# A change to a kernel

A Trainium2 kernel in Tile. Each change is traced through the code before it is run; then its result is given, and at the end why.

## The inputs

From the reference program:

~~~python
D_MODEL = 1024
BATCH = 1
SEQ = 1024
DEPTH = 1
D_MIX = D_MODEL
MLA_HEADS = 4
MLA_NOPE = 128
MLA_ROPE = 64
MLA_V = 128
MLA_WIDTH = MLA_HEADS * MLA_V
Q_LORA = 256
KV_LORA = 128
ROPE_THETA = 10000.0
Q_BLOCK = 128
RW_HEAD = 64
RW_WIDTH = D_MIX - MLA_WIDTH
RW_HEADS = RW_WIDTH // RW_HEAD
W_LORA = 64
A_LORA = 64
RW_GN_EPS = 64e-5
NORM_EPS = 1e-6
MLA_COLS = Q_LORA + KV_LORA + MLA_ROPE
RW_SHIFT_COLS = 3 * RW_WIDTH + W_LORA + A_LORA
GATE_COLS = D_MIX
D_IN = MLA_COLS + RW_SHIFT_COLS + GATE_COLS
kernel_name = 'hymba_mla_rwkv7_sandwich'
_first_inputs = setup_inputs
_narrow_inputs = setup_inputs
~~~

The reference program's inputs, by name, type and shape:

~~~text
x: float32 [1, 1024, 1024]
positions: int32 [1, 1024]
norm_pre_g: float32 [1, 1024]
w_in: float32 [1, 1024, 3136]
mla_q_norm_g: float32 [1, 256]
mla_w_uq: float32 [1, 256, 768]
mla_kv_norm_g: float32 [1, 128]
mla_w_ukv: float32 [1, 128, 1024]
rw_mu: float32 [1, 1664]
rw_w0: float32 [1, 512]
rw_w2: float32 [1, 64, 512]
rw_a0: float32 [1, 512]
rw_a2: float32 [1, 64, 512]
rw_k_k: float32 [1, 512]
rw_k_a: float32 [1, 512]
rw_r_k: float32 [1, 8, 64]
rw_ln_g: float32 [1, 512]
rw_ln_b: float32 [1, 512]
w_out: float32 [1, 1024, 1024]
norm_post_g: float32 [1, 1024]
~~~

## The kernel

This version passes the check below.

~~~python
import math
import concourse.bass as bass
import concourse.tile as tile
from concourse import mybir
F32 = mybir.dt.float32
F32R = mybir.dt.float32r
BF16 = mybir.dt.bfloat16
I32 = mybir.dt.int32
AF = mybir.ActivationFunctionType
ALU = mybir.AluOpType
AX = mybir.AxisListType
PSUM = bass.MemoryType.PSUM
DRAM = bass.MemoryType.DRAM
T = 1024
D = 1024
HALF = 512
CH = 64
NCH = HALF // CH
CO_R, CO_K, CO_V, CO_X, CO_Z = 448, 960, 1472, 1984, 2112
EPS = 1e-6
GN_EPS = 64e-5
LAM = math.exp(-0.5)
SCALE = 192 ** -0.5
V_MU_R, V_MU_K, V_MU_V, V_MU_X = 0, 4, 8, 12
V_W0, V_A0, V_KK, V_KA, V_RK, V_LG, V_LB = 13, 17, 21, 25, 29, 33, 37
V_PRE, V_QG, V_KVG = 41, 49, 51
NV = 52
C_ID, C_MA, C_CA, C_BO, C_CE, C_SC, C_IF = 0, 128, 256, 384, 512, 640, 1160
NC_ = 1192
TWO_PI_PARTS = (6.28125, 0.001934051513671875, 1.2552365660667419e-06, 1.5893254712295857e-08)
def hymba_layer(tc, x, pos, w_in, w_out, w_uq, w_ukv, vecs, w2, a2, consts, post_g, out, dbg=None):
    nc = tc.nc
    V, S, G, PE, SP = nc.vector, nc.scalar, nc.gpsimd, nc.tensor, nc.sync
    uid = [0]
    def alloc(pool, shape, tag, dt=F32, bufs=None):
        uid[0] += 1
        kw = {} if bufs is None else {"bufs": bufs}
        return pool.tile(list(shape), dt, tag=tag, name=f"{tag}_{uid[0]}", **kw)
    def bc(ap, shape):
        return ap.to_broadcast(list(shape))
    with tc.tile_pool(name="cst", bufs=1) as cp, \
            tc.tile_pool(name="dr", bufs=1, space=DRAM) as dp:
        cst = alloc(cp, (128, NC_), "cst")
        vec = alloc(cp, (128, NV), "vec")
        SP.dma_start(cst, consts)
        SP.dma_start(vec, vecs)
        ident = cst[:, C_ID:C_ID + 128]
        maskA = cst[:, C_MA:C_MA + 128]
        causal = cst[:, C_CA:C_CA + 128]
        bones = cst[:, C_BO:C_BO + 128]
        center = cst[:, C_CE:C_CE + 128]
        scmask = cst[:, C_SC:C_SC + 520]
        invf = cst[:, C_IF:C_IF + 32]
        epst = alloc(cp, (128, 2), "epst")
        V.memset(epst[:, 0:1], EPS)
        V.memset(epst[:, 1:2], GN_EPS)
        omm = alloc(cp, (128, 13), "omm")
        V.tensor_scalar(omm, vec[:, 0:13], -1.0, 1.0, ALU.mult, ALU.add)
        oka = alloc(cp, (128, 4), "oka")
        V.tensor_scalar(oka, vec[:, V_KA:V_KA + 4], -1.0, 1.0, ALU.mult, ALU.add)
        nkk = alloc(cp, (128, 4), "nkk")
        V.tensor_scalar(nkk, vec[:, V_KK:V_KK + 4], -1.0, 0.0, ALU.mult, ALU.add)
        plast = alloc(cp, (128, 13), "plast")
        V.memset(plast, 0.0)
        Sst = alloc(cp, (128, 4, 64), "Sst")
        V.memset(Sst, 0.0)
        zs = alloc(dp, (D, T), "zs")
        yrw = alloc(dp, (HALF, T), "yrw")
        cTd = alloc(dp, (2, 128, 3, HALF), "cTd")
        bvd = alloc(dp, (2, 4, 128, HALF), "bvd")
        krd = alloc(dp, (2, 128, 4, 64), "krd")
        phase1(tc, locals())
        phase2(tc, locals())
        if dbg:
            for k_, v_ in dbg.items():
                SP.dma_start(v_, locals()[k_])
def phase1(tc, E):
    nc = tc.nc
    V, S, G, PE, SP = nc.vector, nc.scalar, nc.gpsimd, nc.tensor, nc.sync
    alloc, bc = E["alloc"], E["bc"]
    vec, omm, oka, nkk, plast, Sst = (E[k] for k in ("vec", "omm", "oka", "nkk", "plast", "Sst"))
    ident, maskA, bones, center, scmask = (E[k] for k in ("ident", "maskA", "bones", "center", "scmask"))
    epst, x, w_in, w2, a2 = (E[k] for k in ("epst", "x", "w_in", "w2", "a2"))
    zs, yrw, cTd, krd, bvd = (E[k] for k in ("zs", "yrw", "cTd", "krd", "bvd"))
    with tc.tile_pool(name="p1", bufs=1) as P1, \
            tc.tile_pool(name="p1ps", bufs=2, space=PSUM) as PP:
        def pj(shape=(128, 512)):
            return alloc(PP, shape, "pj", bufs=4)
        def wk(shape=(128, 512)):
            return alloc(PP, shape, "wk", bufs=2)
        def chp(shape=(128, 512)):
            return alloc(PP, shape, "ch", bufs=2)
        def col(c):
            return vec[:, c:c + 1]
        lora = {}
        for nm, src in (("w", w2), ("a", a2)):
            wf = alloc(P1, (128, 512), "wf", bufs=3)
            SP.dma_start(wf[0:64], src)
            SP.dma_start(wf[64:128], src)
            wh = alloc(P1, (128, 512), f"l{nm}h", F32R)
            wl = alloc(P1, (128, 512), f"l{nm}l", F32R)
            G.tensor_scalar(wh, wf, 1.0, 1.0, ALU.mult, ALU.mult)
            G.tensor_tensor(wl, wf, wh.bitcast(F32), ALU.subtract)
            lora[nm] = (wh, wl)
        def stage_a(h):
            uH = alloc(P1, (128, 8, HALF), "uH", F32R)
            uL = alloc(P1, (128, 8, HALF), "uL", F32R)
            for pr in range(2):
                xs = []
                for q in range(2):
                    t = h * 4 + pr * 2 + q
                    xt = alloc(P1, (128, D), "wf", bufs=3)
                    SP.dma_start(xt, x[t * 128:(t + 1) * 128, :])
                    junk = alloc(P1, (128, D), "q", BF16, bufs=2)
                    ss = alloc(P1, (128, 1), "ss1", bufs=4)
                    S.activation(junk, xt, AF.Square, accum_out=ss)
                    sd = alloc(P1, (128, 1), "sd1", bufs=4)
                    S.activation(sd, ss, AF.Sqrt, bias=epst[:, 0:1], scale=1.0 / D)
                    rs = alloc(P1, (128, 1), "rs1", bufs=4)
                    V.reciprocal(rs, sd)
                    V.tensor_scalar_mul(xt, xt, rs)
                    xs.append(xt)
                for k2 in range(4):
                    ps = wk((128, 2, 256))
                    for kk in range(2):
                        kb = k2 * 2 + kk
                        for q in range(2):
                            PE.transpose(ps[:, kk, q * 128:(q + 1) * 128], xs[q][:, kb * 128:(kb + 1) * 128], ident)
                    for kk in range(2):
                        kb = k2 * 2 + kk
                        sl = slice(pr * 256, pr * 256 + 256)
                        S.activation(uH[:, kb, sl], ps[:, kk], AF.Copy, scale=col(V_PRE + kb))
                        V.scalar_tensor_tensor(uL[:, kb, sl], ps[:, kk], col(V_PRE + kb),
                                               uH[:, kb, sl].bitcast(F32), ALU.mult, ALU.subtract)
            return uH, uL
        def load_w(src, shape):
            wf = alloc(P1, shape, "wf", bufs=3)
            SP.dma_start(wf, src)
            wh = alloc(P1, shape, "wh", F32R, bufs=2)
            wl = alloc(P1, shape, "wl", F32R, bufs=2)
            G.tensor_scalar(wh, wf, 1.0, 1.0, ALU.mult, ALU.mult)
            G.tensor_tensor(wl, wf, wh.bitcast(F32), ALU.subtract)
            return wh, wl
        def proj(u, c0):
            uH, uL = u
            wh, wl = load_w(w_in[:, c0:c0 + 128].rearrange("(k p) n -> p k n", p=128), (128, 8, 128))
            ps = pj()
            n = 0
            for kb in range(8):
                for w_, u_ in ((wh, uH), (wh, uL), (wl, uH)):
                    PE.matmul(ps, w_[:, kb], u_[:, kb], start=(n == 0), stop=(n == 23))
                    n += 1
            return ps
        def shifted(ps, vi, tag, bufs):
            q = alloc(P1, (128, 512), "q", bufs=2)
            S.activation(q, ps, AF.Copy, scale=omm[:, vi:vi + 1])
            o = alloc(P1, (128, 512), tag, bufs=bufs)
            V.scalar_tensor_tensor(o[:, 1:512], ps[:, 0:511], col(vi), q[:, 1:512], ALU.mult, ALU.add)
            V.scalar_tensor_tensor(o[:, 0:1], plast[:, vi:vi + 1], col(vi), q[:, 0:1], ALU.mult, ALU.add)
            S.copy(plast[:, vi:vi + 1], ps[:, 511:512])
            return o
        def lora_in(h, u):
            px = shifted(proj(u, CO_X), V_MU_X, "v", 1)
            th = alloc(P1, (128, 512), "sq")
            S.activation(th[0:64], px[0:64], AF.Tanh)
            xw = alloc(P1, (128, 512), "xw", F32R)
            xa = alloc(P1, (128, 512), "xa", F32R)
            V.tensor_copy(xw[0:64], th[0:64])
            V.tensor_tensor(xw[64:128], th[0:64], xw[0:64].bitcast(F32), ALU.subtract)
            V.tensor_copy(xa[64:128], px[64:128])
            V.tensor_tensor(xa[0:64], px[64:128], xa[64:128].bitcast(F32), ALU.subtract)
            return xw, xa
        def lora_mm(nm, xx, cb):
            wh, wl = lora[nm]
            ps = pj()
            PE.matmul(ps, wh[:, cb * 128:(cb + 1) * 128], xx, start=True, stop=False)
            PE.matmul(ps, wl[:, cb * 128:(cb + 1) * 128], xx, start=False, stop=True)
            return ps
        def block_tiles():
            return dict(
                LS=alloc(P1, (128, NCH, 2, 128), "LS", bufs=3),
                SV=alloc(P1, (128, NCH, 2, 64), "SV", bufs=3),
                BK=alloc(P1, (128, NCH, 2, 64), "BK", bufs=3),
                AB=alloc(P1, (128, NCH, 128), "AB", bufs=3),
                TT=alloc(P1, (128, NCH, 64), "TT", bufs=3),
                Dg=alloc(P1, (128, NCH), "Dg", bufs=3),
            )
        def prep(h, u, xx, cb, bt):
            LS, SV, BK, AB, Dg = (bt[k] for k in ("LS", "SV", "BK", "AB", "Dg"))
            xw, xa = xx
            pw = lora_mm("w", xw, cb)
            sg = alloc(P1, (128, NCH, 65), "sg")
            G.memset(sg[:, :, 0:1], 0.0)
            S.activation(sg[:, :, 1:65], pw.rearrange("p (c t) -> p c t", t=64), AF.Sigmoid, bias=col(V_W0 + cb))
            pa = lora_mm("a", xa, cb)
            a = alloc(P1, (128, 512), "a")
            S.activation(a, pa, AF.Sigmoid, bias=col(V_A0 + cb))
            cs = alloc(P1, (128, NCH, 65), "cs")
            V.tensor_tensor_scan(cs.rearrange("p c t -> p (c t)"), scmask, sg.rearrange("p c t -> p (c t)"),
                                 0.0, ALU.mult, ALU.add)
            Ed = sg
            S.activation(Ed, cs, AF.Exp, scale=-LAM)
            Ei = cs[:, :, 1:65]
            S.activation(Ei, Ei, AF.Exp, scale=LAM)
            V.tensor_copy(Dg, Ed[:, :, 64])
            k = shifted(proj(u, CO_K + cb * 128), V_MU_K + cb, "k", 1)
            sq = alloc(P1, (128, 512), "sq")
            S.activation(sq, k, AF.Square, scale=col(V_KK + cb))
            pss = wk((128, 512))
            for c in range(NCH):
                for e in range(2):
                    r = slice(e * 64, e * 64 + 64)
                    PE.matmul(pss[r, c:c + 1], sq[r, c * 64:(c + 1) * 64], bones[r, e * 64:e * 64 + 1],
                              start=True, stop=True)
            rn = alloc(P1, (128, NCH), "rn", bufs=2)
            V.tensor_scalar_max(rn, pss[:, 0:NCH], 1e-24)
            V.reciprocal(rn, rn)
            rs = alloc(P1, (128, NCH, 2), "rs", bufs=2)
            G.memset(rs, 1.0)
            G.tensor_copy(rs[0:64, :, 0], rn[0:64])
            G.tensor_copy(rs[64:128, :, 1], rn[64:128])
            kf = alloc(P1, (128, 512), "kf")
            G.tensor_scalar(kf, a, col(V_KA + cb), oka[:, cb:cb + 1], ALU.mult, ALU.add)
            V.tensor_tensor(kf, k, kf, ALU.mult)
            aE = a
            V.tensor_tensor(aE.rearrange("p (c t) -> p c t", t=64), a.rearrange("p (c t) -> p c t", t=64), Ei, ALU.mult)
            pl = alloc(P1, (128, NCH, 3, 64), "pl")
            k3 = k.rearrange("p (c t) -> p c t", t=64)
            V.scalar_tensor_tensor(pl[:, :, 1], k3, nkk[:, cb:cb + 1], aE.rearrange("p (c t) -> p c t", t=64),
                                   ALU.mult, ALU.mult)
            kf3 = kf.rearrange("p (c t) -> p c t", t=64)
            V.tensor_tensor(pl[0:64, :, 2], kf3[0:64], Ei[0:64], ALU.mult)
            V.tensor_tensor(pl[64:128, :, 0], kf3[64:128], Ei[64:128], ALU.mult)
            for e in range(2):
                r = slice(e * 64, e * 64 + 64)
                V.scalar_tensor_tensor(LS[r, :, e, 0:64], k3[r], vec[r, V_KK + cb:V_KK + cb + 1], Ed[r, :, 0:64],
                                       ALU.mult, ALU.mult)
            rr = shifted(proj(u, CO_R + cb * 128), V_MU_R + cb, "r", 1)
            r3 = rr.rearrange("p (c t) -> p c t", t=64)
            for e in range(2):
                r = slice(e * 64, e * 64 + 64)
                V.tensor_tensor(LS[r, :, e, 64:128], r3[r], Ed[r, :, 1:65], ALU.mult)
            rk = alloc(P1, (128, 512), "sq")
            V.scalar_tensor_tensor(rk, rr, col(V_RK + cb), kf, ALU.mult, ALU.mult)
            v = shifted(proj(u, CO_V + cb * 128), V_MU_V + cb, "v", 1)
            pb = pj()
            PE.matmul(pb, bones, rk, start=True, stop=True)
            bv = alloc(P1, (128, 512), "st", bufs=3)
            V.tensor_tensor(bv, pb, v, ALU.mult)
            SP.dma_start(bvd[h, cb], bv)
            pv = wk((128, 4, 128))
            for w_ in range(4):
                PE.transpose(pv[:, w_], v[:, w_ * 128:(w_ + 1) * 128], ident)
            S.copy(SV[64:128, 0::2, 0, :], pv[0:64, :, 0:64])
            V.tensor_copy(SV[64:128, 1::2, 0, :], pv[64:128, :, 0:64])
            S.copy(SV[0:64, 0::2, 1, :], pv[0:64, :, 64:128])
            V.tensor_copy(SV[0:64, 1::2, 1, :], pv[64:128, :, 64:128])
            for c4 in range(0, NCH, 4):
                pX = wk((128, 4, 128))
                pY = wk((128, 4, 128))
                for ci in range(4):
                    c = c4 + ci
                    for e in range(2):
                        r = slice(e * 64, e * 64 + 64)
                        o = slice(64 - e * 64, 128 - e * 64)
                        PE.matmul(pX[r, ci], pl[r, c, 1], LS[r, c, e, :], start=True, stop=True)
                        PE.matmul(pY[o, ci], pl[r, c, 2 - 2 * e], LS[r, c, e, :], start=True, stop=True)
                for ci in range(4):
                    c = c4 + ci
                    V.scalar_tensor_tensor(AB[:, c], pX[:, ci], rn[:, c:c + 1], maskA, ALU.mult, ALU.mult)
                for e in range(2):
                    o = slice(64 - e * 64, 128 - e * 64)
                    V.tensor_tensor(LS[o, c4:c4 + 4, e, :], pY[o],
                                    bc(maskA[o].unsqueeze(1), (64, 4, 128)), ALU.mult)
            for e in range(2):
                r = slice(e * 64, e * 64 + 64)
                pB = wk((128, NCH, 64))
                for c in range(NCH):
                    PE.transpose(pB[:, c], pl[r, c, 1 - e:3 - e].rearrange("p a b -> p (a b)"), ident[r, r])
                V.tensor_tensor(BK[:, :, e], pB, bc(rs[:, :, e:e + 1], (128, NCH, 64)), ALU.mult)
        def inverse(h, g, bts):
            sa = alloc(E["dp"], (2, 2, 2, NCH, 32, 32), f"sa{h}{g}")
            sx = alloc(E["dp"], (2, 2, NCH, 32, 32), f"sx{h}{g}")
            st = alloc(E["dp"], (2, 2, 2, NCH, 32, 32), f"st{h}{g}")
            for l in range(2):
                G.memset(bts[l]["TT"], 0.0)
                for e in range(2):
                    for b in range(2):
                        p0 = e * 64 + b * 32
                        SP.dma_start(sa[l, e, b].rearrange("c j t -> j c t"),
                                     bts[l]["AB"][p0:p0 + 32, :, b * 32:b * 32 + 32])
            At = alloc(P1, (64, 32, 32), "At")
            SP.dma_start(At, sa.rearrange("l e b c j t -> (l e b c) j t"))
            X = alloc(P1, (64, 32, 32), "X")
            Xf = X.rearrange("p i c -> p (i c)")
            G.memset(X, 0.0)
            G.memset(Xf[:, 0::33], 1.0)
            for j in range(31):
                n, w = 31 - j, j + 1
                tmp = alloc(P1, (64, 256), "tmp", bufs=2)
                t3 = tmp[:, 0:n * w].rearrange("p (n w) -> p n w", w=w)
                V.tensor_tensor(t3, bc(At[:, j, j + 1:32].unsqueeze(2), (64, n, w)),
                                bc(X[:, j, 0:w].unsqueeze(1), (64, n, w)), ALU.mult)
                V.tensor_tensor(X[:, j + 1:32, 0:w], X[:, j + 1:32, 0:w], t3, ALU.add)
            Xt = At
            V.tensor_copy(Xt, X.rearrange("p i c -> p c i"))
            for l in range(2):
                for e in range(2):
                    r0 = (l * 2 + e) * 16
                    SP.dma_start(sx[l, e], X[r0:r0 + 8])
            SP.dma_start(st.rearrange("l e b c j t -> (l e b c) j t"), Xt)
            X1 = alloc(P1, (128, 2, NCH, 32), "X1")
            X2T = alloc(P1, (128, NCH, 32), "X2T")
            for l in range(2):
                for e in range(2):
                    p0 = e * 64
                    q = l * 2 + e
                    SP.dma_start(X1[p0:p0 + 32, l], sx[l, e].rearrange("c i j -> i c j"))
                    SP.dma_start(X2T[q * 32:q * 32 + 32], st[l, e, 1].rearrange("c j t -> j c t"))
                    for b in range(2):
                        SP.dma_start(bts[l]["TT"][p0 + b * 32:p0 + b * 32 + 32, :, b * 32:b * 32 + 32],
                                     st[l, e, b].rearrange("c j t -> j c t"))
            pF = chp((128, NCH, 32))
            for c in range(NCH):
                for l in range(2):
                    for e in range(2):
                        q = l * 2 + e
                        r = slice(e * 64, e * 64 + 32)
                        PE.matmul(pF[q * 32:q * 32 + 32, c], bts[l]["AB"][r, c, 32:64], X1[r, l, c], start=True, stop=True)
            F = alloc(P1, (128, NCH, 32), "F")
            V.tensor_copy(F, pF)
            for l in range(2):
                pG = chp((128, NCH, 32))
                for c in range(NCH):
                    for e in range(2):
                        q = slice((l * 2 + e) * 32, (l * 2 + e) * 32 + 32)
                        r = slice(e * 64, e * 64 + 32)
                        PE.matmul(pG[r, c], F[q, c], X2T[q, c], start=True, stop=True)
                V.tensor_copy(bts[l]["TT"][0:32, :, 32:64], pG[0:32])
                S.copy(bts[l]["TT"][64:96, :, 32:64], pG[64:96])
        def chain(h, g, bts):
            LS, SV, BK, AB, TT, Dg = ([bt[k] for bt in bts] for k in ("LS", "SV", "BK", "AB", "TT", "Dg"))
            YT = alloc(P1, (128, 2, HALF), "YT", bufs=1)
            ev = (slice(0, 64), slice(64, 128))
            le = [(l, e) for l in range(2) for e in range(2)]
            for l in range(2):
                G.tensor_copy(SV[l][0:64, 0, 0, :], Sst[0:64, 2 * g + l])
                G.tensor_copy(SV[l][64:128, 0, 1, :], Sst[64:128, 2 * g + l])
            for c in range(NCH):
                pR = chp((128, 2, 64))
                for l, e in le:
                    PE.matmul(pR[ev[e], l], LS[l][:, c, e, 0:64], SV[l][:, c, e], start=True, stop=True)
                pY = chp((128, 2, 64))
                for l, e in le:
                    PE.matmul(pY[ev[e], l], SV[l][:, c, e], LS[l][:, c, e, 64:128], start=(l == 0), stop=False,
                              skip_group_check=True)
                Rs = alloc(P1, (128, 2, 64), "Rs", bufs=2)
                V.tensor_copy(Rs, pR)
                SD = alloc(P1, (128, 2, 64), "SD", bufs=2)
                for l, e in le:
                    G.tensor_tensor(SD[ev[e], l], SV[l][ev[e], c, e, :], bc(Dg[l][ev[e], c:c + 1], (64, 64)), ALU.mult)
                pU = chp((128, 2, 64))
                for l, e in le:
                    PE.matmul(pU[ev[e], l], TT[l][ev[e], c], Rs[ev[e], l], start=True, stop=True)
                for l in range(2):
                    S.copy(SV[l][0:64, c, 0, :], pU[0:64, l])
                    V.tensor_copy(SV[l][64:128, c, 1, :], pU[64:128, l])
                pS = chp((128, 2, 64))
                for l, e in le:
                    PE.matmul(pS[ev[e], l], BK[l][:, c, e], SV[l][:, c, e], start=True, stop=True)
                for l, e in le:
                    PE.matmul(pY[ev[e], l], SV[l][ev[e], c, e], AB[l][ev[e], c, 64:128], start=False, stop=True,
                              skip_group_check=True)
                for l, e in le:
                    dst = SV[l][ev[e], c + 1, e, :] if c + 1 < NCH else Sst[ev[e], 2 * g + l]
                    V.scalar_tensor_tensor(dst, pS[ev[e], l], Dg[l][ev[e], c:c + 1], SD[ev[e], l], ALU.mult, ALU.add)
                S.copy(YT[:, :, c * 64:(c + 1) * 64], pY)
            for l in range(2):
                cb = 2 * g + l
                bv = alloc(P1, (128, 512), "bv")
                SP.dma_start(bv, bvd[h, cb])
                pc = chp()
                PE.matmul(pc, center, YT[:, l], start=True, stop=True)
                ysq = alloc(P1, (128, 512), "ysq")
                S.activation(ysq, pc, AF.Square)
                pvv = chp()
                PE.matmul(pvv, bones, ysq, start=True, stop=True)
                rstd = alloc(P1, (128, 512), "rstd")
                S.activation(rstd, pvv, AF.Ln, bias=epst[:, 1:2], scale=1.0 / 64)
                S.activation(rstd, rstd, AF.Exp, scale=-0.5)
                yn = alloc(P1, (128, 512), "st", bufs=3)
                V.tensor_tensor(yn, pc, rstd, ALU.mult)
                V.scalar_tensor_tensor(yn, yn, col(V_LG + cb), bv, ALU.mult, ALU.add)
                SP.dma_start(yrw[cb * 128:(cb + 1) * 128, h * HALF:(h + 1) * HALF], yn)
        def mla_in(h, u):
            uH, uL = u
            pss = [pj((128, 448)) for _ in range(3)] + [wk((128, 448))]
            for k2 in range(4):
                wh, wl = load_w(w_in[k2 * 256:(k2 + 1) * 256, 0:448].rearrange("(k p) n -> p k n", p=128), (128, 2, 448))
                for t in range(4):
                    tk = slice(t * 128, (t + 1) * 128)
                    for kk in range(2):
                        kb = k2 * 2 + kk
                        PE.matmul(pss[t], uH[:, kb, tk], wh[:, kk], start=(kb == 0), stop=False, skip_group_check=True)
                        PE.matmul(pss[t], uH[:, kb, tk], wl[:, kk], start=False, stop=False, skip_group_check=True)
                        PE.matmul(pss[t], uL[:, kb, tk], wh[:, kk], start=False, stop=(kb == 7), skip_group_check=True)
            for t in range(4):
                cq = alloc(P1, (128, 384), "cq", bufs=2)
                kr = alloc(P1, (128, 64), "kr", bufs=2)
                ss = alloc(P1, (128, 2), "mss", bufs=2)
                V.tensor_copy(cq, pss[t][:, 0:384])
                S.copy(kr, pss[t][:, 384:448])
                SP.dma_start(krd[h, :, t], kr)
                junk = alloc(P1, (128, 1024), "q", BF16, bufs=2)
                S.activation(junk[:, 0:256], cq[:, 0:256], AF.Square, accum_out=ss[:, 0:1])
                S.activation(junk[:, 256:384], cq[:, 256:384], AF.Square, accum_out=ss[:, 1:2])
                S.activation(ss[:, 0:1], ss[:, 0:1], AF.Sqrt, bias=epst[:, 0:1], scale=1.0 / 256)
                S.activation(ss[:, 1:2], ss[:, 1:2], AF.Sqrt, bias=epst[:, 0:1], scale=1.0 / 128)
                V.reciprocal(ss, ss)
                V.tensor_scalar_mul(cq[:, 0:256], cq[:, 0:256], ss[:, 0:1])
                V.tensor_scalar_mul(cq[:, 256:384], cq[:, 256:384], ss[:, 1:2])
                ps = wk((128, 3, 128))
                for b in range(3):
                    PE.transpose(ps[:, b], cq[:, b * 128:(b + 1) * 128], ident)
                cT = alloc(P1, (128, 3, 128), "st", bufs=3)
                V.tensor_tensor(cT, ps, bc(vec[:, V_QG:V_QG + 3].unsqueeze(2), (128, 3, 128)), ALU.mult)
                SP.dma_start(cTd[h, :, :, t * 128:(t + 1) * 128], cT)
        def zgate(h, u, b0, b1):
            for b in range(b0, b1):
                ps = proj(u, CO_Z + b * 128)
                zt = alloc(P1, (128, 512), "st", bufs=3)
                S.activation(zt, ps, AF.Silu)
                SP.dma_start(zs[b * 128:(b + 1) * 128, h * HALF:(h + 1) * HALF], zt)
        for h in range(2):
            u = stage_a(h)
            xx = lora_in(h, u)
            for g in range(2):
                bts = []
                for l in range(2):
                    bt = block_tiles()
                    prep(h, u, xx, 2 * g + l, bt)
                    bts.append(bt)
                inverse(h, g, bts)
                chain(h, g, bts)
            mla_in(h, u)
            zgate(h, u, 0, 8)
def phase2(tc, E):
    nc = tc.nc
    V, S, G, PE, SP = nc.vector, nc.scalar, nc.gpsimd, nc.tensor, nc.sync
    alloc, bc = E["alloc"], E["bc"]
    vec, epst, ident, causal, invf = (E[k] for k in ("vec", "epst", "ident", "causal", "invf"))
    x, pos, w_out, w_uq, w_ukv, post_g, out = (E[k] for k in ("x", "pos", "w_out", "w_uq", "w_ukv", "post_g", "out"))
    zs, yrw, cTd, krd = (E[k] for k in ("zs", "yrw", "cTd", "krd"))
    with tc.tile_pool(name="pw", bufs=1) as PW, \
            tc.tile_pool(name="p2ps", bufs=2, space=PSUM) as PP:
        yT = alloc(PW, (128, 4, T), "yT")
        woH = alloc(PW, (128, 8, D), "woH", F32R)
        woL = alloc(PW, (128, 8, D), "woL", F32R)
        def ps_s():
            return alloc(PP, (128, 1024), "ss", bufs=2)
        def wk(shape=(128, 512)):
            return alloc(PP, shape, "wk", bufs=2)
        def acc(shape=(128, 512)):
            return alloc(PP, shape, "acc", bufs=2)
        def split(dst_h, dst_l, src, eng_h=None, eng_l=None):
            if eng_h is S:
                S.copy(dst_h, src)
            else:
                G.tensor_scalar(dst_h, src, 1.0, 1.0, ALU.mult, ALU.mult)
            (eng_l or V).tensor_tensor(dst_l, src, dst_h.bitcast(F32), ALU.subtract)
        with tc.tile_pool(name="pa", bufs=1) as PA:
            cqH = alloc(PA, (128, 2, T), "cqH", F32R)
            cqL = alloc(PA, (128, 2, T), "cqL", F32R)
            ckH = alloc(PA, (128, T), "ckH", F32R)
            ckL = alloc(PA, (128, T), "ckL", F32R)
            uqH = alloc(PA, (128, 2, 768), "uqH", F32R)
            uqL = alloc(PA, (128, 2, 768), "uqL", F32R)
            ukH = alloc(PA, (128, 1024), "ukH", F32R)
            ukL = alloc(PA, (128, 1024), "ukL", F32R)
            krT = alloc(PA, (128, 2, T), "krT", F32R)
            qrT = alloc(PA, (128, 4, T), "qrT", F32R)
            with tc.tile_pool(name="ps", bufs=1) as P2:
                posi = alloc(P2, (128, 8), "posi", I32)
                SP.dma_start(posi, pos)
                posf = alloc(P2, (128, 8), "posf")
                V.tensor_copy(posf, posi)
                sh = (128, 8, 32)
                ang = alloc(P2, sh, "ang")
                for t in range(8):
                    V.tensor_scalar_mul(ang[:, t], invf, posf[:, t:t + 1])
                kq = alloc(P2, sh, "kq")
                MAGIC = 12582912.0
                V.tensor_scalar_mul(kq, ang, 1.0 / (2 * math.pi))
                V.tensor_scalar_add(kq, kq, MAGIC)
                V.tensor_scalar_add(kq, kq, -MAGIC)
                for part in TWO_PI_PARTS:
                    V.scalar_tensor_tensor(ang, kq, -part, ang, ALU.mult, ALU.add)
                sint = alloc(P2, sh, "sint")
                cost = alloc(P2, sh, "cost")
                def wrap(dst, src, off):
                    V.tensor_scalar_add(dst, src, off)
                    V.tensor_scalar(kq, dst, math.pi, -2 * math.pi, ALU.is_gt, ALU.mult)
                    V.tensor_tensor(dst, dst, kq, ALU.add)
                    V.tensor_scalar(kq, dst, -math.pi, 2 * math.pi, ALU.is_lt, ALU.mult)
                    V.tensor_tensor(dst, dst, kq, ALU.add)
                    V.tensor_scalar(dst, dst, 3.1415925, -3.1415925, ALU.min, ALU.max)
                    S.activation(dst, dst, AF.Sin)
                wrap(sint, ang, 0.0)
                wrap(cost, ang, math.pi / 2)
                for h in range(2):
                    ct = alloc(P2, (128, 3, HALF), "ct", bufs=1)
                    SP.dma_start(ct, cTd[h])
                    sl = slice(h * HALF, (h + 1) * HALF)
                    split(cqH[:, :, sl], cqL[:, :, sl], ct[:, 0:2], S)
                    split(ckH[:, sl], ckL[:, sl], ct[:, 2], S)
                wf = alloc(P2, (128, 2, 768), "wf", bufs=2)
                SP.dma_start(wf, w_uq.rearrange("(k p) n -> p k n", p=128))
                split(uqH, uqL, wf)
                wf = alloc(P2, (128, 1024), "wf", bufs=2)
                SP.dma_start(wf, w_ukv)
                split(ukH, ukL, wf)
                krt = alloc(P2, (128, 8, 64), "krt")
                for h in range(2):
                    SP.dma_start(krt[:, h * 4:h * 4 + 4], krd[h])
                def rope(dst, src, nh, cs, sn):
                    t1 = alloc(P2, (128, 256), "rt1")
                    t2 = alloc(P2, (128, 256), "rt2")
                    n = 1
                    for s_ in src[..., 0:32].shape[1:]:
                        n *= s_
                    shp = list(src.shape[1:-1]) + [32]
                    a1 = t1[:, 0:n].rearrange("p (a b) -> p a b", b=32)
                    a2_ = t2[:, 0:n].rearrange("p (a b) -> p a b", b=32)
                    V.tensor_tensor(a1, src[:, :, 0:32], cs, ALU.mult)
                    V.tensor_tensor(a2_, src[:, :, 32:64], sn, ALU.mult)
                    V.tensor_tensor(dst[:, :, 0:32], a1, a2_, ALU.subtract)
                    t3 = alloc(P2, (128, 256), "rt1")
                    t4 = alloc(P2, (128, 256), "rt2")
                    a3 = t3[:, 0:n].rearrange("p (a b) -> p a b", b=32)
                    a4 = t4[:, 0:n].rearrange("p (a b) -> p a b", b=32)
                    V.tensor_tensor(a3, src[:, :, 32:64], cs, ALU.mult)
                    V.tensor_tensor(a4, src[:, :, 0:32], sn, ALU.mult)
                    V.tensor_tensor(dst[:, :, 32:64], a3, a4, ALU.add)
                kro = alloc(P2, (128, 8, 64), "kro")
                rope(kro, krt, 8, cost, sint)
                kst = alloc(P2, (128, 2, 8, 2, 64), "kst")
                krr = alloc(P2, (128, 8, 64), "krr", F32R)
                S.copy(krr, kro)
                for d_ in range(2):
                    G.tensor_scalar(kst[:, 0, :, d_], krr.bitcast(F32), 1.0, 1.0, ALU.mult, ALU.mult)
                    V.tensor_tensor(kst[:, 1, :, d_], kro, krr.bitcast(F32), ALU.subtract)
                for p_ in range(2):
                    for t4 in range(2):
                        ps = wk()
                        for t in range(4):
                            PE.transpose(ps[:, t * 128:(t + 1) * 128],
                                         kst[:, p_, t4 * 4 + t].rearrange("p d c -> p (d c)"), ident)
                        S.copy(krT[:, p_, t4 * 512:(t4 + 1) * 512], ps)
                uqr_h = uqH.rearrange("p k (h c) -> p k h c", c=192)
                uqr_l = uqL.rearrange("p k (h c) -> p k h c", c=192)
                for t in range(8):
                    tk = slice(t * 128, (t + 1) * 128)
                    ps = acc((128, 4, 64))
                    n = 0
                    for kb in range(2):
                        for l_, r_ in ((cqH, uqr_h), (cqH, uqr_l), (cqL, uqr_h)):
                            PE.matmul(ps, l_[:, kb, tk], r_[:, kb, :, 128:192], start=(n == 0), stop=(n == 5))
                            n += 1
                    qo = alloc(P2, (128, 4, 64), "qo", bufs=2)
                    rope(qo, ps, 4, bc(cost[:, t].unsqueeze(1), (128, 4, 32)), bc(sint[:, t].unsqueeze(1), (128, 4, 32)))
                    qs = alloc(P2, (128, 4, 2, 64), "qs", bufs=2)
                    qrr = alloc(P2, (128, 4, 64), "qrr", F32R, bufs=2)
                    S.copy(qrr, qo)
                    G.tensor_scalar(qs[:, :, 0], qrr.bitcast(F32), 1.0, 1.0, ALU.mult, ALU.mult)
                    V.tensor_tensor(qs[:, :, 1], qo, qrr.bitcast(F32), ALU.subtract)
                    pt = wk((128, 4, 128))
                    for hd in range(4):
                        PE.transpose(pt[:, hd], qs[:, hd].rearrange("p d c -> p (d c)"), ident)
                    S.copy(qrT[:, :, tk], pt)
            with tc.tile_pool(name="ph", bufs=1) as P2:
                def head(hd):
                    qT = alloc(P2, (128, 2, T), "qT", F32R)
                    kT = alloc(P2, (128, 2, T), "kT", F32R)
                    vt = alloc(P2, (128, 2, 8, 128), "vt", F32R)
                    c0 = hd * 192
                    for t2 in range(2):
                        sl = slice(t2 * 512, (t2 + 1) * 512)
                        ps = acc()
                        n = 0
                        for kb in range(2):
                            for l_, r_ in ((uqH, cqH), (uqH, cqL), (uqL, cqH)):
                                PE.matmul(ps, l_[:, kb, c0:c0 + 128], r_[:, kb, sl], start=(n == 0), stop=(n == 5))
                                n += 1
                        S.copy(qT[:, 0, sl], ps)
                        V.tensor_tensor(qT[:, 1, sl], ps, qT[:, 0, sl].bitcast(F32), ALU.subtract)
                        ps = acc()
                        k0 = hd * 256
                        for n, (l_, r_) in enumerate(((ukH, ckH), (ukH, ckL), (ukL, ckH))):
                            PE.matmul(ps, l_[:, k0:k0 + 128], r_[:, sl], start=(n == 0), stop=(n == 2))
                        S.copy(kT[:, 0, sl], ps)
                        V.tensor_tensor(kT[:, 1, sl], ps, kT[:, 0, sl].bitcast(F32), ALU.subtract)
                        ps = acc((128, 4, 128))
                        for t in range(4):
                            tk = slice(t2 * 512 + t * 128, t2 * 512 + (t + 1) * 128)
                            for n, (l_, r_) in enumerate(((ckH, ukH), (ckH, ukL), (ckL, ukH))):
                                PE.matmul(ps[:, t], l_[:, tk], r_[:, k0 + 128:k0 + 256], start=(n == 0), stop=(n == 2))
                        S.copy(vt[:, 0, t2 * 4:t2 * 4 + 4], ps)
                        V.tensor_tensor(vt[:, 1, t2 * 4:t2 * 4 + 4], ps, vt[:, 0, t2 * 4:t2 * 4 + 4].bitcast(F32), ALU.subtract)
                    for g in range(4):
                        PH = alloc(P2, (128, 8, 256), "PH", F32R)
                        PL = alloc(P2, (128, 8, 256), "PL", F32R)
                        for qi in range(2):
                            i = 2 * g + qi
                            e = (i + 1) * 128
                            tk = slice(i * 128, e)
                            sc = ps_s()
                            for b0 in range(0, e, 512):
                                b1 = min(e, b0 + 512)
                                ks = slice(b0, b1)
                                for n, (l_, r_) in enumerate((
                                        (qT[:, 0, tk], kT[:, 0, ks]), (qT[:, 0, tk], kT[:, 1, ks]), (qT[:, 1, tk], kT[:, 0, ks]),
                                        (qrT[:, hd, tk], krT[:, 0, ks]), (qrT[:, hd, tk], krT[:, 1, ks]))):
                                    PE.matmul(sc[:, ks], l_, r_, start=(n == 0), stop=(n == 4))
                            V.tensor_tensor(sc[:, tk], sc[:, tk], causal, ALU.add)
                            mx = alloc(P2, (128, 1), "mx", bufs=4)
                            V.reduce_max(mx, sc[:, 0:e], axis=AX.X)
                            V.tensor_scalar_mul(mx, mx, -SCALE)
                            pr = alloc(P2, (128, T), "pr", bufs=2)
                            sm = alloc(P2, (128, 1), "sm", bufs=4)
                            S.activation(pr[:, 0:e], sc[:, 0:e], AF.Exp, bias=mx, scale=SCALE, accum_out=sm)
                            V.reciprocal(sm, sm)
                            V.tensor_scalar_mul(pr[:, 0:e], pr[:, 0:e], sm)
                            for b0 in range(0, i + 1, 4):
                                nb = min(4, i + 1 - b0)
                                pt = wk((128, 4, 128))
                                for j in range(nb):
                                    PE.transpose(pt[:, j], pr[:, (b0 + j) * 128:(b0 + j + 1) * 128], ident)
                                o = slice(qi * 128, qi * 128 + 128)
                                S.copy(PH[:, b0:b0 + nb, o], pt[:, 0:nb])
                                V.tensor_tensor(PL[:, b0:b0 + nb, o], pt[:, 0:nb], PH[:, b0:b0 + nb, o].bitcast(F32), ALU.subtract)
                        py = acc((128, 256))
                        nk = 2 * g + 2
                        for j in range(nk):
                            o = slice(128, 256) if j == nk - 1 else slice(0, 256)
                            for n, (l_, r_) in enumerate(((vt[:, 0, j], PH[:, j, o]), (vt[:, 0, j], PL[:, j, o]), (vt[:, 1, j], PH[:, j, o]))):
                                PE.matmul(py[:, o], l_, r_, start=(j == 0 and n == 0), stop=(j == nk - 1 and n == 2),
                                          skip_group_check=True)
                        zt = alloc(P2, (128, 256), "zt", bufs=2)
                        tk = slice(g * 256, (g + 1) * 256)
                        SP.dma_start(zt, zs[hd * 128:(hd + 1) * 128, tk])
                        V.tensor_tensor(yT[:, hd, tk], py, zt, ALU.mult)
                for hd in range(4):
                    head(hd)
        with tc.tile_pool(name="po", bufs=1) as P2:
            for kb in range(8):
                wf = alloc(P2, (128, D), "wf", bufs=2)
                SP.dma_start(wf, w_out[kb * 128:(kb + 1) * 128, :])
                split(woH[:, kb], woL[:, kb], wf, None, G)
            pg = alloc(P2, (128, D), "pg")
            SP.dma_start(pg, post_g.partition_broadcast(128))
            for t in range(8):
                tk = slice(t * 128, (t + 1) * 128)
                xr = alloc(P2, (128, D), "xr", bufs=2)
                SP.dma_start(xr, x[tk, :])
                yw = alloc(P2, (128, 4, 128), "yw", bufs=2)
                SP.dma_start(yw, yrw[:, tk].rearrange("(c p) t -> p c t", p=128))
                zw = alloc(P2, (128, 4, 128), "zw", bufs=2)
                SP.dma_start(zw, zs[HALF:, tk].rearrange("(c p) t -> p c t", p=128))
                for cb in range(4):
                    V.scalar_tensor_tensor(yw[:, cb], yw[:, cb], vec[:, V_LB + cb:V_LB + cb + 1], zw[:, cb], ALU.add, ALU.mult)
                wH = alloc(P2, (128, 8, 128), "ywH", F32R, bufs=2)
                wL = alloc(P2, (128, 8, 128), "ywL", F32R, bufs=2)
                split(wH[:, 0:4], wL[:, 0:4], yT[:, :, tk], S, G)
                split(wH[:, 4:8], wL[:, 4:8], yw, S, G)
                po = ps_s()
                for nb in range(2):
                    ns = slice(nb * 512, (nb + 1) * 512)
                    n = 0
                    for kb in range(8):
                        for l_, r_ in ((wH, woH), (wH, woL), (wL, woH)):
                            PE.matmul(po[:, ns], l_[:, kb], r_[:, kb, ns], start=(n == 0), stop=(n == 23))
                            n += 1
                junk = alloc(P2, (128, D), "junk", BF16)
                ss = alloc(P2, (128, 1), "oss", bufs=2)
                S.activation(junk, po, AF.Square, accum_out=ss)
                S.activation(ss, ss, AF.Sqrt, bias=epst[:, 0:1], scale=1.0 / D)
                V.reciprocal(ss, ss)
                o = alloc(P2, (128, D), "o", bufs=2)
                V.scalar_tensor_tensor(o, po, ss, pg, ALU.mult, ALU.mult)
                G.tensor_tensor(o, o, xr, ALU.add)
                SP.dma_start(out[tk, :], o)
INV_FREQ = [
    1.0, 0.7498942017555237, 0.5623413324356079, 0.4216965138912201, 0.3162277638912201, 0.23713737726211548,
    0.17782793939113617, 0.1333521455526352, 0.10000000149011612, 0.0749894231557846, 0.05623413249850273,
    0.04216964915394783, 0.03162277489900589, 0.023713737726211548, 0.017782794311642647, 0.013335213996469975,
    0.009999999776482582, 0.007498942315578461, 0.005623413249850273, 0.0042169648222625256, 0.003162277629598975,
    0.0023713738191872835, 0.0017782794311642647, 0.0013335214462131262, 0.0010000000474974513, 0.0007498941849917173,
    0.000562341301701963, 0.0004216965171508491, 0.0003162277571391314, 0.00023713737027719617, 0.00017782794020604342,
    0.0001333521504420787]
def _constants():
    import numpy as np
    c = np.zeros((128, NC_), np.float32)
    p = np.arange(128)
    c[:, C_ID:C_ID + 128] = np.eye(128)
    j, t = (p % 64)[:, None], np.arange(64)[None, :]
    c[:, C_MA:C_MA + 64] = j < t
    c[:, C_MA + 64:C_MA + 128] = j <= t
    c[:, C_CA:C_CA + 128] = np.where(p[:, None] >= p[None, :], 0.0, -1e30)
    same = (p[:, None] // 64) == (p[None, :] // 64)
    c[:, C_BO:C_BO + 128] = same
    c[:, C_CE:C_CE + 128] = np.eye(128) - same / 64.0
    c[:, C_SC:C_SC + 520] = (np.arange(520) % 65 != 0)[None, :]
    c[:, C_IF:C_IF + 32] = np.array(INV_FREQ, np.float32)[None, :]
    return c
def _arrays(inputs):
    import numpy as np
    g = {k: np.asarray(v) for k, v in inputs.items()}
    def cols(v):
        return np.asarray(v).reshape(-1, 128).T
    mu = g["rw_mu"][0]
    vecs = np.concatenate([
        cols(mu[0:512]), cols(mu[512:1024]), cols(mu[1024:1536]), cols(mu[1536:1664]),
        cols(g["rw_w0"][0]), cols(g["rw_a0"][0]), cols(g["rw_k_k"][0]), cols(g["rw_k_a"][0]),
        cols(g["rw_r_k"][0]), cols(g["rw_ln_g"][0]), cols(g["rw_ln_b"][0]),
        cols(g["norm_pre_g"][0]), cols(g["mla_q_norm_g"][0]), cols(g["mla_kv_norm_g"][0])], axis=1)
    return {
        "x": g["x"][0], "pos": g["positions"].reshape(8, 128).T, "w_in": g["w_in"][0], "w_out": g["w_out"][0],
        "w_uq": g["mla_w_uq"][0], "w_ukv": g["mla_w_ukv"][0], "vecs": vecs, "w2": g["rw_w2"][0], "a2": g["rw_a2"][0],
        "consts": _constants(), "post_g": g["norm_post_g"][0],
    }
def kernel(**inputs):
    import numpy as _np
    import concourse.bacc as _bacc
    import concourse.tile as _tile
    from concourse import mybir as _mybir
    from concourse.bass_utils import run_bass_kernel_spmd as _run
    nc = _bacc.Bacc("TRN2", target_bir_lowering=False, num_devices=1)
    arrays, args = {}, []
    for name, a in _arrays(inputs).items():
        a = _np.ascontiguousarray(a)
        arrays[f"in_{name}_dram"] = a
        args.append(nc.dram_tensor(f"in_{name}_dram", a.shape, _mybir.dt.from_np(a.dtype), kind="ExternalInput").ap())
    o = nc.dram_tensor("out_0_dram", (T, D), _mybir.dt.float32, kind="ExternalOutput").ap()
    with _tile.TileContext(nc) as tc:
        hymba_layer(tc, *args, o)
    r = _run(nc, [arrays], core_ids=[0])
    return r.results[0]["out_0_dram"].reshape(1, T, D)
~~~

## The check

Each version is built for the chip and then run in the instruction-level simulator with its race detector on. The run must end, and the outputs must be finite and agree with the reference within bounds. A version can fail by a data race, a semaphore race, a deadlock, NaN or inf, wrong values, a read of memory that it has not written, or a refusal by the build. The simulator fills memory that was never written with NaN and refuses most reads of bytes that still belong to an earlier tile. Tile gives a tile its slot at its first write; tiles of one tag take their slots in the order in which the code first writes them, while other ready work may be reordered; a deadlock over slots is found when the kernel is built. The race detector takes semaphore waits and drains, with what follows from them, as order. Queue order serves between TensorE's matmuls and transposes, except in the row-tile case below; on another engine it does not order a compute instruction's write after an earlier compute instruction's read, whatever the distance. It also counts as data races, when nothing orders them, two engines on one PSUM bank and 32-partition quadrant, reads included; two matmuls from different row tiles of one tiling mode into one bank and quadrant; and two Pool instructions in which different Q7 cores both read or both write the same 16 partitions, the cores being counted from each operand's start partition. A wait on an engine's compute instruction covers its earlier compute instructions. Most reads of SBUF or PSUM bytes last written under another tensor's name are refused, padding included.

## Change 1, to the kernel above

~~~diff
--- before.py
+++ after.py
@@ -178,7 +178,7 @@
             return ps
         def block_tiles():
             return dict(
-                LS=alloc(P1, (128, NCH, 2, 128), "LS", bufs=3),
+                LS=alloc(P1, (128, NCH, 2, 128), "LS", bufs=1),
                 SV=alloc(P1, (128, NCH, 2, 64), "SV", bufs=3),
                 BK=alloc(P1, (128, NCH, 2, 64), "BK", bufs=3),
                 AB=alloc(P1, (128, NCH, 128), "AB", bufs=3),
@@ -433,6 +433,7 @@
                 SP.dma_start(zs[b * 128:(b + 1) * 128, h * HALF:(h + 1) * HALF], zt)
         for h in range(2):
             u = stage_a(h)
+            mla_in(h, u)
             xx = lora_in(h, u)
             for g in range(2):
                 bts = []
@@ -442,7 +443,6 @@
                     bts.append(bt)
                 inverse(h, g, bts)
                 chain(h, g, bts)
-            mla_in(h, u)
             zgate(h, u, 0, 8)
 def phase2(tc, E):
     nc = tc.nc
~~~

### Trace

1. The diff, hunk by hunk.
   - Hunk 1: in `block_tiles`, the tag "LS" goes from `bufs=3` to `bufs=1`. Shape (128, 8, 2, 128) F32, 8192 bytes per partition per slot; the pool shrinks by 16 KiB.
   - Hunk 2: `mla_in(h, u)` is now called right after `stage_a(h)`, before `lora_in`.
   - Hunk 3: the old call after the `g` loop is removed. Tags touched by the move: "wf", "wh", "wl", "q", "cq", "kr", "mss", "st", PSUM "pj" and "wk", DRAM `krd` and `cTd`.

2. The LS slots, first trip h=0, g=0. The loop runs `bt = block_tiles()`, `prep(h, u, xx, 2 * g + l, bt)`, `bts.append(bt)` for l=0 and l=1, and only then `inverse` and `chain`. Each `block_tiles()` makes a new LS tile of tag "LS". For l=0 the first write is `V.scalar_tensor_tensor(LS[r, :, e, 0:64], k3[r], ...)` in `prep`; it takes the only slot. For l=1 the same line is the first write of the second LS tile and needs a slot of the same tag.

3. Does the first LS tile release before then? Its accessors include, in `prep` l=0, the matmuls `PE.matmul(pX[r, ci], pl[r, c, 1], LS[r, c, e, :], ...)`, and the `LS[o, c4:c4 + 4, e, :]` writes. Then in `chain`, `PE.matmul(pR[ev[e], l], LS[l][:, c, e, 0:64], SV[l][:, c, e], ...)` and `LS[l][:, c, e, 64:128]` with l=0, for c=0..7. A release depends on all accessors of the tile, so LS(l=0) is released only after the pY matmul at c=7 of the chain with l=0.

4. Can that matmul run without LS(l=1)? At c=0, `pR` gathers both l; the matmul for l=1 reads LS(l=1), which has no bytes until prep l=1. `V.tensor_copy(Rs, pR)` reads all of pR, both l. Then `pU` uses `Rs`, `SV[l]` is updated, `pS` and the next `SV[l][ev[e], c + 1, e, :]` follow. So the l=0 matmul at c=1 needs SV[0] at c=1, which needs pS at l=0, which needs `pU[0:64, 0]`, whose matmul reads `Rs[ev[e], 0]`, written by the copy that waits for LS(l=1). Also, `inverse` reads `bts[1]["AB"]`, written from `pX` of prep l=1, which reads LS(l=1); TT of l=0 comes out of that joint inverse through `At`, X and `st`.

5. The cycle then is: LS(l=1) first write waits for the release of LS(l=0); the release waits for chain reads of LS(l=0) at c=1..7; those wait for TT and Rs, which wait for LS(l=1). Reordering by the scheduler does not break it, since every edge is a data dependency or the slot. Two slots would be the smallest count that lets one pair live together; one cannot. Could the tile be handed over without waiting, so that stale bytes are read? Tile emits the wait conditions for slots from a release, so no slot is shared early. The slot deadlock is found at the build.

6. The moved `mla_in`. It needs `u` only, from `stage_a`, and `epst`, `vec`, `ident`, all written earlier. PSUM: `pss = [pj((128, 448)) for _ in range(3)] + [wk((128, 448))]` takes three of four pj slots and one of two wk slots. All four accumulators are written at k2=0, t=0..3; then `ps = wk((128, 3, 128))` takes the other wk slot. stage_a's wk tiles are first written earlier and finish on their own data. No cycle arises there: the pss readers `V.tensor_copy(cq, pss[t][:, 0:384])` and `S.copy(kr, ...)` need only cq, kr slots, bufs=2, freed after their t.

7. SBUF tags in the move. "wf" bufs=3: `load_w` tiles free after the two G instructions. "st" bufs=3: `cT` frees after its DMA to `cTd`. "q" takes `junk`, bufs=2, freed by its Square activations. `uH`, `uL` stay alive to `zgate`, as before, since `zgate` still ends the h body. `plast` is not touched by `mla_in`, so the shift state is unchanged. `krd[h]` and `cTd[h]` are still written before phase2 reads them. The order change is harmless.

8. Space falls, since LS gives back 16384 bytes and the move adds no tag. No build refusal over space arises.

9. Weighing: the move closes cleanly. The single LS slot meets two LS tiles that must live together in the first group, on every schedule, at h=0, g=0, l=1. The forecast is a deadlock over the LS slot, found when the kernel is built, before any values exist.

Verdict before the run: it deadlocks (chance of passing: 2 in 100).

### Result

The version deadlocked.

~~~text
DeadlockException: Deadlock detected!
Tile TT_341_1801 (needed by I-2060, InstMemset from kernel.py::286) is waiting for a slot of tag 'TT' of pool 'p1' (bufs=3); all of that tag's slots are held by TT_103_473, TT_148_728, TT_296_1546.
Tile X_386_2067 (needed by I-2068, InstMemset from kernel.py::296) is waiting for a slot of tag 'X' of pool 'p1' (bufs=1); all of that tag's slots are held by X_193_994.
Tile sg_299_1551 (needed by I-1552, InstMemset from kernel.py::193) is waiting for a slot of tag 'sg' of pool 'p1' (bufs=1); all of that tag's slots are held by sg_151_733.
Tile rs_357_1878 (needed by I-1879, InstMemset from kernel.py::219) is waiting for a slot of tag 'rs' of pool 'p1' (bufs=2); all of that tag's slots are held by rs_164_805, rs_312_1623.
Tile LS_144_724 (needed by I-817, InstTensorScalarPtr from kernel.py::236) is waiting for a slot of tag 'LS' of pool 'p1' (bufs=1); all of that tag's slots are held by LS_99_469.
Tile bv_286_1527 (needed by I-1528, InstDMACopy from kernel.py::381) is waiting for a slot of tag 'bv' of pool 'p1' (bufs=1); all of that tag's slots are held by bv_280_1512.
Tile k_308_1597 (needed by I-1598, InstTensorScalarPtr from kernel.py::158) is waiting for a slot of tag 'k' of pool 'p1' (bufs=1); all of that tag's slots are held by k_160_779.
Tile r_320_1670 (needed by I-1671, InstTensorScalarPtr from kernel.py::158) is waiting for a slot of tag 'r' of pool 'p1' (bufs=1); all of that tag's slots are held by r_172_852.
Tile q_326_1709 (needed by I-1710, InstActivation from kernel.py::156) is waiting for a slot of tag 'q' of pool 'p1' (bufs=2); all of that tag's slots are held by q_307_1595, q_319_1668.
Tile wh_368_1935 (needed by I-1937, InstTensorScalarPtr from kernel.py::141) is waiting for a slot of tag 'wh' of pool 'p1' (bufs=2); all of that tag's slots are held by wh_349_1821, wh_361_1894.
[cut]
~~~

## Trying a fix

Steps 2 to 5 found this fault: LS_144_724, needed by I-817, is the second tile of the first pair, and LS_99_469 holds the only slot under `bufs=1`. A repair must supply two slots; the moved `mla_in` stays.

~~~diff
--- before.py
+++ after.py
@@ -179,5 +179,5 @@
         def block_tiles():
             return dict(
-                LS=alloc(P1, (128, NCH, 2, 128), "LS", bufs=1),
+                LS=alloc(P1, (128, NCH, 2, 128), "LS", bufs=2),
                 SV=alloc(P1, (128, NCH, 2, 64), "SV", bufs=3),
                 BK=alloc(P1, (128, NCH, 2, 64), "BK", bufs=3),
~~~

Two slots hold the pair that `inverse` and `chain` need together. The next group's LS tile must now wait for a release by the previous chain, which uses no tag that a later `prep` can take first: its `st` tiles come earlier in the code and its PSUM tag is `ch`. The tag still uses 8 KiB less per partition than with three slots. The remaining risk is a fault from the moved `mla_in` that the deadlock hid; its slot counts appear to suffice. Chance of passing: 93 in 100.

The patched version passed the check.

The run confirms that two LS slots let the build finish with `mla_in` moved; the patched version was not run on a chip. The patch cures the fault for the check. It gives back 8192 of the 16384 bytes saved per partition. Restoring `bufs=3` on the same line would also give each tile of a pair its own slot, but it would undo hunk 1. The move was not tested alone.

## Why change 1 failed

The check states that a tile takes its slot at its first write. That a release waits for all accessors of the tile is how Tile works; the message does not print it. The unchanged kernel's `bufs=3` protected these lines, since each tile of a pair had a slot of its own. The printed waits on the other tags stand behind this one (likely).

On a chip. The build stops while the instructions are being ordered, so no program exists and nothing reaches a chip.

The trace in hindsight. Steps 2 to 5 decided it, and they hold. Steps 6 and 7 hold the move of `mla_in` harmless; the patched version keeps that move and passed, so the run agrees with them, together with two LS slots. Step 5's remark that two slots suffice for a pair has now been run and holds. Step 8's 16384 bytes are right for one slot; the patched version saves 8192 per partition.

To carry over. When a tag's `bufs` is cut, count how many of its tiles must be first written before the earliest one's last access can run; here `inverse` needs the AB of both l, each made from its own LS tile, before `chain` can finish with either LS tile.
